# A change to a kernel

A Trainium2 kernel in raw Bass. Each change is traced through the code before it is run; then its result is given, and at the end why.

## The inputs

From the reference program:

~~~python
D_MODEL = 1024
BATCH = 1
SEQ = 512
DEPTH = 2
GRID_W = 64
ROPE_THETA = 10000.0
ATTN_HEADS = 8
ATTN_KV_HEADS = 2
ATTN_HEAD_DIM = 64
ATTN_WIDTH = ATTN_HEADS * ATTN_HEAD_DIM
KV_WIDTH = ATTN_KV_HEADS * ATTN_HEAD_DIM
Q_BLOCK = 128
CONV_CH = D_MODEL - ATTN_WIDTH
CONV_WIDTH = 31
CONV_PAD = CONV_WIDTH // 2
L0_IN = ATTN_WIDTH + 2 * KV_WIDTH + 2 * CONV_CH
RET_HEADS = 4
RET_KEY_DIM = D_MODEL // RET_HEADS
RET_VAL_DIM = 2 * RET_KEY_DIM
RET_QK_WIDTH = RET_HEADS * RET_KEY_DIM
RET_V_WIDTH = RET_HEADS * RET_VAL_DIM
L1_IN = 2 * RET_QK_WIDTH + 2 * RET_V_WIDTH
RET_CHUNK = 128
FFN_HIDDEN = -(-8 * D_MODEL // (3 * 256)) * 256
DEEPNORM_ALPHA = (2 * DEPTH) ** 0.25
DEEPNORM_BETA = (8 * DEPTH) ** -0.25
LN_EPS = 1e-5
RMS_EPS = 1e-6
kernel_name = 'hybrid_attn_conv_retention_encoder'
_drawn_inputs = setup_inputs
def setup_inputs(seed: int = 0) -> dict:
    key = jax.random.key(seed)
    ks = iter(jax.random.split(key, 40))
    def normal(shape, scale):
        return jax.random.normal(next(ks), shape, jnp.float32) * scale
    def gain(n):
        return 1.0 + normal((n,), 0.02)
    base_decay = jnp.asarray(np.log(1.0 - 2.0 ** (-5.0 - np.arange(RET_HEADS))), jnp.float32)
    d = D_MODEL
    inp = {}
    inp['x'] = normal((BATCH, SEQ, d), 1.0)
    inp['l0_w_in'] = normal((d, L0_IN), d ** -0.5)
    inp['l0_q_norm_g'] = gain(ATTN_HEAD_DIM)
    inp['l0_k_norm_g'] = gain(ATTN_HEAD_DIM)
    inp['l0_dw_w'] = normal((CONV_WIDTH, CONV_CH), CONV_WIDTH ** -0.5)
    inp['l0_dw_b'] = normal((CONV_CH,), 0.02)
    inp['l0_conv_norm_g'] = gain(CONV_CH)
    inp['l0_conv_norm_b'] = normal((CONV_CH,), 0.02)
    inp['l0_w_out'] = normal((ATTN_WIDTH + CONV_CH, d), (ATTN_WIDTH + CONV_CH) ** -0.5 * DEEPNORM_BETA)
    inp['l0_ln_mix_g'] = gain(d)
    inp['l0_ln_mix_b'] = normal((d,), 0.02)
    inp['l0_ffn_w_gate'] = normal((d, FFN_HIDDEN), d ** -0.5)
    inp['l0_ffn_w_up'] = normal((d, FFN_HIDDEN), d ** -0.5)
    inp['l0_ffn_w_down'] = normal((FFN_HIDDEN, d), FFN_HIDDEN ** -0.5 * DEEPNORM_BETA)
    inp['l0_ln_ffn_g'] = gain(d)
    inp['l0_ln_ffn_b'] = normal((d,), 0.02)
    inp['l1_w_in'] = normal((d, L1_IN), d ** -0.5)
    inp['l1_log_decay_fwd'] = base_decay * (1.0 + normal((RET_HEADS,), 0.05))
    inp['l1_log_decay_bwd'] = base_decay * (1.0 + normal((RET_HEADS,), 0.05))
    inp['l1_ret_norm_g'] = gain(RET_V_WIDTH)
    inp['l1_w_out'] = normal((RET_V_WIDTH, d), RET_V_WIDTH ** -0.5 * DEEPNORM_BETA)
    inp['l1_ln_mix_g'] = gain(d)
    inp['l1_ln_mix_b'] = normal((d,), 0.02)
    inp['l1_ffn_w_gate'] = normal((d, FFN_HIDDEN), d ** -0.5)
    inp['l1_ffn_w_up'] = normal((d, FFN_HIDDEN), d ** -0.5)
    inp['l1_ffn_w_down'] = normal((FFN_HIDDEN, d), FFN_HIDDEN ** -0.5 * DEEPNORM_BETA)
    inp['l1_ln_ffn_g'] = gain(d)
    inp['l1_ln_ffn_b'] = normal((d,), 0.02)
    return inp
def setup_inputs(seed=0):
    import zlib
    import numpy as np
    out = dict(_drawn_inputs(seed))
    spreads = {}
    factors = {'l0_q_norm_g': 8.0,
     'l0_k_norm_g': 8.0,
     'l0_dw_b': 8.0,
     'l0_conv_norm_g': 8.0,
     'l0_conv_norm_b': 8.0,
     'l1_ret_norm_g': 23.91,
     'l1_ln_mix_g': 2.69,
     'l1_ln_mix_b': 2.761,
     'l1_ln_ffn_g': 7.813,
     'l1_ln_ffn_b': 8.713}
    for name, (base, spread) in spreads.items():
        noise = np.random.default_rng([zlib.crc32(name.encode()), seed]).standard_normal(out[name].shape)
        drawn = base * np.exp(spread * noise) if base else spread * noise
        out[name] = __import__('jax').numpy.asarray(drawn.astype(out[name].dtype))
    for name, factor in factors.items():
        out[name] = (out[name] * factor).astype(out[name].dtype)
    return out
~~~

## The kernel

This version passes the check below. Parts that the changes do not touch are left out, as marked.

~~~python
from contextlib import ExitStack
import numpy as np
import concourse.bass as bass
from concourse import mybir
ALU = mybir.AluOpType
ACT = mybir.ActivationFunctionType
AX = mybir.AxisListType
F32 = mybir.dt.float32
F32R = mybir.dt.float32r
P = 128
SEQ = 512
D = 1024
TT = SEQ // P
KD = D // P
N = 512
HIDDEN = 2816
NH = HIDDEN // P
CHUNK = 2048
ALPHA = 4.0 ** 0.25
LN_EPS, RMS_EPS = 1e-5, 1e-6
# ... lines 21 to 23 left out
CT = 4
TAPS = 31
PAD = TAPS // 2
RH, RK, RV = 4, 256, 512
SPAN = 2 * SEQ - P
C_GLU = (0, 5)
# ... lines 30 to 32 left out
C_FFN0 = 11
C_DOWN0 = C_FFN0 + NH
C_RET = C_DOWN0 + NH // 2
C_OUT1 = C_RET + 6 * RH
C_FFN1 = C_OUT1 + 8
# ... lines 38 to 40 left out
SIDE_A, SIDE_B = (0, 1, 4, 5), (2, 3, 6, 7)
# ... lines 42 to 44 left out
BATCH = 4
# ... lines 46 to 53 left out
def build_encoder(nc, ins, out):
    ctx = ExitStack()
    with ctx:
        top = [-(-nc.sbuf_base // 32) * 32]
        def place(name, shape, dt, at=None):
            size = 4 * int(np.prod(shape[1:]))
            offset = top[0] if at is None else at
            if at is None:
                top[0] += -(-size // 32) * 32
            return nc.alloc_sbuf_tensor_at(name, shape, dt, offset=offset)
        x_tok = place("x_tok", [P, TT, D], F32)
# ... lines 65 to 67 left out
        raw = [place(f"raw{s}", [P, CHUNK], F32) for s in range(2)]
        w_hi = [place(f"w_hi{s}", [P, CHUNK], F32R) for s in range(2)]
# ... lines 70 to 75 stand in the diff
        qk_gain = place("qk_gain", [P, 2, HD], F32)
        rope0 = place("rope0", [P, TT, 2, HD // 2], F32)
        decay = place("decay", [P, 2, RH], F32)
        ret_gain = place("ret_gain", [P, RH * RV // P], F32)
# ... lines 80 to 85 stand in the diff
        q_ms = place("q_ms", [P, TT, HEADS], F32)
        q_scale = place("q_scale", [P, TT, HEADS], F32)
# ... lines 88 to 96 left out
        KB = 1024
# ... lines 98 to 115 left out
        z_hi = place("z_hi", [P, SEQ + 2 * PAD], F32R, xt_at + 24 * KB)
        z_lo = place("z_lo", [P, SEQ + 2 * PAD], F32R, xt_at + 28 * KB)
        zpad = place("zpad", [P, CT, SEQ + 2 * PAD], F32, work + 80 * KB)
# ... lines 119 to 140 left out
        ps = ctx.enter_context(nc.psum_tensor("ps", [P, 8, N], F32))
        def f32(ap):
            return ap.bitcast(F32)
        def sem(name):
            return ctx.enter_context(nc.semaphore(name))
# ... lines 146 to 150 left out
        out_landed = sem("out_landed")
        hi_made = sem("hi_made")
        lo_made = sem("lo_made")
        seam_lo_made = sem("seam_lo_made")
# ... lines 155 to 157 left out
        dve_own = sem("dve_own")
        stats_seen = sem("stats_seen")
# ... lines 160 to 165 stand in the diff
        resid_read = sem("resid_read")
        gate_read = sem("gate_read")
        up_read = sem("up_read")
# ... lines 169 to 171 left out
        z_made = sem("z_made")
# ... lines 173 to 179 left out
        z_hi_made = sem("z_hi_made")
        z_lo_made = sem("z_lo_made")
# ... lines 182 to 197 left out
        kT_lo_made = sem("kT_lo_made")
# ... lines 199 to 236 left out
        g_read = sem("g_read")
# ... lines 238 to 257 left out
        class Chunk:
            def __init__(self, first, turn=0, stride=2):
                self.s = first % 2
                self.first = first
                self.c = first + stride * turn
                self.nth = first // 2 + stride // 2 * turn
                self.lo = self.c + 1 - 2 * sum(first >= seam for seam in SEAMS)
        def wait_split(eng, c):
            for n, seam in enumerate(SEAMS):
                if seam <= c < seam + 2:
                    eng.wait_ge(seam_lo_made, 2 * n + c - seam + 1)
                    return
            eng.wait_ge(lo_made, Chunk(c).lo)
# ... lines 271 to 278 left out
        def make_hi(act, ch):
            act.wait_ge(raw_landed[ch.s], 16 * ch.nth + 16)
            if ch.first >= 2:
                act.wait_ge(chunk_used, ch.c - 1)
            act.activation(w_hi[ch.s][:], raw[ch.s][:], ACT.Copy).then_inc(hi_made, 1)
        def make_lo(eng, ch, made=lo_made):
            eng.wait_ge(hi_made, ch.c + 1)
            eng.tensor_tensor(w_lo[ch.s][:], raw[ch.s][:], f32(w_hi[ch.s][:]), ALU.subtract)\
               .then_inc(made, 1)
# ... lines 288 to 291 left out
        def _(sp):
# ... lines 293 to 295 left out
            for t in range(TT):
                sp.dma_start(x_tok[:, t, :], ins["x"][0, t * P:(t + 1) * P, :]).then_inc(x_landed[t], 16)
# ... lines 298 to 306 left out
            def norm_params(d, name):
                sp.dma_start(ln_gb[:, 0, :], ins[f"{name}_g"].partition_broadcast(P)).then_inc(gb_landed, 16)
                sp.dma_start(ln_gb[:, 1, :], ins[f"{name}_b"].partition_broadcast(P)).then_inc(gb_landed, 16)
            def ffn_loads(layer, c_ffn, c_down):
                for i in range(2):
                    for k, w in enumerate((gate_w[layer], up_w[layer])):
                        load(sp, Chunk(c_ffn + 2 * i + k), w[:, :, i * 256:i * 256 + 256])
                with sp.Fori(2, NH // 2) as i:
                    load(sp, Chunk(c_ffn, i), gate_w[layer][:, :, bass.ds(i * 256, 256)], looped=True)
# ... lines 316 to 322 stand in the diff
            norm_params(0, "l0_ln_mix")
# ... lines 324 to 330 stand in the diff
                    for c in range(2):
                        load(sp, Chunk(C_RET + c + 6 * h), W1[:, :, D * c + RK * h:D * c + RK * h + 256])
                for c in range(4):
                    col = 2 * D + RH * RV * (c // 2) + RV * h
                    load(sp, Chunk(C_RET + 2 + c + 6 * h), W1[:, 4 * (c % 2):4 * (c % 2) + 4, col:col + RV])
            for j in range(8):
                if j == 2:
                    sp.wait_ge(rot_made, 4 * RH)
                    norm_params(2, "l1_ln_mix")
                kt, col = 4 * (j % 4), N * (j // 4)
# ... lines 341 to 349 stand in the diff
            def mine(instruction):
                own[0] += 1
                instruction.then_inc(pool_own, 1)
                pool.wait_ge(pool_own, own[0])
            mine(nc.gpsimd.memset(ident[:], 0.0))
            mine(nc.gpsimd.affine_select(out=ident[:], in_=ident[:], compare_op=ALU.not_equal, fill=1.0,
                                         base=0, pattern=[[-1, P]], channel_multiplier=1))
            mine(nc.gpsimd.memset(minus_one[:], -1.0))
            nc.gpsimd.memset(minus_half[:], -0.5).then_inc(consts_made, 1)
            nc.gpsimd.memset(zpad[:], 0.0).then_inc(consts_made, 1)
# ... lines 360 to 362 left out
            for x in range(2):
                for out_half, (a, b) in enumerate(((0, 1), (1, 0))):
                    for in_half, table in enumerate((a, b)):
                        dims = slice(HD // 2 * in_half, HD // 2 * (in_half + 1))
# ... lines 367 to 375 stand in the diff
                    pool.wait_ge(part_tapped, n + 2)
                    if n:
                        pool.wait_ge(part_added, n)
                    nc.gpsimd.tensor_tensor(acc[:, 1, :], acc[:, 1, :], tap_part[:, n % 4, :], ALU.add)\
# ... lines 380 to 396 left out
            def diagonals(b):
                first, count = BATCH * b, min(BATCH, TAPS - BATCH * b)
# ... lines 399 to 424 left out
            def divide_outputs(n):
# ... lines 426 to 431 left out
                mine(nc.gpsimd.tensor_tensor(o, o_raw[n % 2][:, :, 0, :], o_raw[n % 2][:, :, 1, :], ALU.add))
                nc.gpsimd.tensor_tensor(o, o, row_inv[:, steps].unsqueeze(2).broadcast_to([P, GROUP, HD]), ALU.mult)\
                    .then_inc(o_divided, 1)
            for s in range(STEPS):
# ... lines 436 to 451 stand in the diff
            mine(nc.gpsimd.tensor_tensor(behind[:], ahead[:], mask[:], ALU.subtract))
            base = own[0]
            with pool.Fori(0, RH) as h:
# ... lines 455 to 459 left out
                pool.wait_ge(pool_own, base + 2 * h + 2)
                nc.gpsimd.tensor_tensor(mask[:], mask[:], mask_b[:], ALU.add).then_inc(exponent_made, 1)
                for t in range(TT):
# ... lines 463 to 471 stand in the diff
                             (qk_gain[:, 0, :], ins["l0_q_norm_g"].partition_broadcast(P)),
# ... lines 473 to 477 left out
            def xT_tile_hi(stage, t):
                for half in range(2):
                    n = 8 * stage + 2 * t + half
                    act.wait_ge(turned, n + 1)
                    nc.scalar.activation(xT_hi[:, 4 * half:4 * half + 4, t * P:(t + 1) * P],
                                         ps[:, t + 4 * half, :].rearrange("p (k c) -> p k c", c=P), ACT.Copy)\
                        .then_inc(xT_hi_made, 1)
# ... lines 485 to 490 left out
            def tap_products(count):
                ct = 1
                for k in range(tapped[0], min(tapped[0] + count, TAPS)):
                    tap = conv_par[:, ct, k:k + 1]
                    if k == 0:
                        act.wait_ge(par_landed, 16 * 6)
                        act.wait_ge(z_made, ct + 1)
                        nc.scalar.activation(acc[:, ct, :], zpad[:, ct, k:k + SEQ], ACT.Identity, scale=tap,
                                             bias=conv_par[:, ct, TAPS:TAPS + 1]).then_inc(part_tapped, 1)
# ... lines 500 to 517 left out
            def q_tile_hi(t):
                act.wait_ge(q_in_psum, t + 1)
                nc.scalar.activation(qT_hi[:, t, :, :], ps[:, SIDE_A[t], :].rearrange("p (j c) -> p j c", c=P), ACT.Copy)\
                    .then_inc(qT_hi_made, 1)
# ... lines 522 to 524 left out
            for t in range(TT):
                act.wait_ge(part_made, PM_KV + t + 1) if t < TT - 1 else act.wait_ge(chunk_used, C_KV + 1)
                nc.scalar.activation(k_sq[:, t, :], ps[:, SIDE_B[t], 0:KV * HD], ACT.Square).then_inc(k_sq_made, 1)
                nc.scalar.activation(v_parts[:, t, :, 0, :], ps[:, SIDE_B[t], KV * HD:2 * KV * HD].rearrange("p (g d) -> p g d", d=HD),
                                     ACT.Copy).then_inc(v_hi_made, 1)
# ... lines 530 to 532 left out
            for g in range(KV):
                act.wait_ge(k_in_psum, g + 1)
                for side in range(2):
                    rows = slice(HD * side, HD * side + HD)
                    nc.scalar.activation(kT_hi[rows, g, side, :], ps[rows, K_BANKS[g], :], ACT.Copy).then_inc(kT_hi_made, 1)
            tap_products(6)
            for t in range(TT):
                act.wait_ge(part_made, PM_Q + t + 1) if t < TT - 1 else act.wait_ge(chunk_used, C_Q + 2)
                nc.scalar.activation(q_sq[:, t, :], ps[:, SIDE_A[t], :], ACT.Square).then_inc(q_sq_made, 1)
                if t == 0:
                    make_hi(act, Chunk(C_GLU[1] + 1))
            tap_products(3)
            tap_products(5)
# ... lines 546 to 557 stand in the diff
                    act.wait_ge(max_made, s + 1)
                    if s >= 3:
# ... lines 560 to 565 stand in the diff
                    if u >= 3:
                        act.wait_ge(head_done, u - 2)
                    nc.scalar.activation(probT_hi[:, u % 3, :], ps[:, TURN_BANKS[u % 2], :], ACT.Copy)\
# ... lines 569 to 589 left out
                if s >= CONV_TO_FEATURES:
                    ct = s - CONV_TO_FEATURES
                    act.wait_ge(conv_back, ct + 1)
                    nc.scalar.activation(swished[:, ct, :], ps[:, BACK_BANKS[ct], :], ACT.Silu,
                                         bias=conv_par[:, ct, TAPS + 2:TAPS + 3],
                                         scale=conv_par[:, ct, TAPS + 1:TAPS + 2]).then_inc(silu_made, 1)
                    act.wait_ge(silu_made, ct + 1)
                    nc.scalar.activation(catT_hi[:, 4 + ct, :], swished[:, ct, :], ACT.Copy).then_inc(swish_hi_made, 1)
            def copy_outputs(n):
# ... lines 599 to 601 left out
                nc.scalar.activation(o_raw[n % 2][:], ps[:, OUT_BANKS[n % 2], :].rearrange("p (h c d) -> p h c d", c=2, d=HD),
                                     ACT.Copy).then_inc(o_copied, 1)
            def output_hi(t):
                act.wait_ge(o_turned, t + 1)
                nc.scalar.activation(catT_hi[:, 0:4, t * P:(t + 1) * P], ps[:, SPARE, :].rearrange("p (j c) -> p j c", c=P),
                                     ACT.Copy).then_inc(att_hi_made, 1)
            for s in range(LAST_STEP):
# ... lines 609 to 621 stand in the diff
                with act.Fori(0, NH // 2) as i:
                    for m in range(2):
                        if m == 0:
                            act.wait_ge(part_made, pm + 2 * i + 1)
                        else:
                            make_hi(act, Chunk(c_ffn + 2, i))
                            act.wait_ge(chunk_used, c_ffn + 2 * i + 1)
                        act.wait_ge(up_read, f0 + 2 * i + m + 1)
                        nc.scalar.activation(tmp[m][:], ps[:, m, :], ACT.Silu).then_inc(gate_read, 1)
                    for m in range(2):
                        act.wait_ge(up_read, f0 + 2 * i + m + 3)
                        nc.scalar.activation(hT_hi[:, bass.ds(2 * i + m, 1), :], tmp[2 + m][:].unsqueeze(1), ACT.Copy)\
                            .then_inc(h_hi_made, 1)
                    make_hi(act, Chunk(c_ffn + 3, i))
                for j in range(NH // 2 - 2):
# ... lines 637 to 645 stand in the diff
                for x, dst in ((0, rq_hi), (1, rk_hi)):
                    for half in range(2):
                        act.wait_ge(rot_made, 4 * h + 2 * x + half + 1)
                        nc.scalar.activation(dst[:, half, :], tmp[2 + half][:], ACT.Copy).then_inc(rot_hi, 1)
# ... lines 650 to 654 left out
                for t in range(TT):
                    if t < TT - 1:
                        act.wait_ge(part_made, PM_RET + 8 * h + 2 + t + 1)
                    else:
                        act.wait_ge(chunk_used, C_RET + 6 * h + 4)
                    nc.scalar.activation(rv_hi[:, t, :], ps[:, SIDE_B[t], :], ACT.Copy).then_inc(rv_hi_made, 1)
# ... lines 661 to 667 left out
                for t in range(TT):
                    if t < TT - 1:
                        act.wait_ge(part_made, PM_RET + 8 * h + 5 + t + 1)
                    else:
                        act.wait_ge(chunk_used, C_RET + 6 * h + 6)
# ... lines 673 to 676 left out
                    nc.scalar.activation(tmp[2 + t % 2][:], ps[:, SIDE_A[t], :], ACT.Silu).then_inc(g_read, 1)
                make_hi(act, Chunk(C_RET + 7, h, 6))
            for q in range(32):
# ... lines 680 to 686 left out
                nc.scalar.activation(yT_hi[:, q % 8, :], ps[:, y_bank(q), :], ACT.Copy,
# ... lines 688 to 695 stand in the diff
                n, per_turn, turn = 0, 0, 0
                def value(self):
                    return self.n + self.per_turn * self.turn if self.per_turn else self.n
            own = Own()
            def mine(instruction, wait=True):
                instruction.then_inc(dve_own, 1)
                own.n += 1
                if wait:
                    dve.wait_ge(dve_own, own.value())
            def xT_tile_lo(stage, t):
                for half in range(2):
                    n = 8 * stage + 2 * t + half
                    dve.wait_ge(xT_hi_made, n + 1)
                    spot = (slice(None), slice(4 * half, 4 * half + 4), slice(t * P, (t + 1) * P))
                    nc.vector.tensor_tensor(xT_lo[spot], ps[:, t + 4 * half, :].rearrange("p (k c) -> p k c", c=P),
                                            f32(xT_hi[spot]), ALU.subtract).then_inc(xT_lo_made, 1)
# ... lines 712 to 755 left out
            def q_tile_lo(t):
                dve.wait_ge(qT_hi_made, t + 1)
                nc.vector.tensor_tensor(qT_lo[:, t, :, :], ps[:, SIDE_A[t], :].rearrange("p (j c) -> p j c", c=P),
                                        f32(qT_hi[:, t, :, :]), ALU.subtract).then_inc(qT_lo_made, 1)
# ... lines 760 to 772 left out
            for g in range(KV):
                for side in range(2):
                    rows = slice(HD * side, HD * side + HD)
                    dve.wait_ge(kT_hi_made, 2 * g + side + 1)
                    nc.vector.tensor_tensor(kT_lo[rows, g, side, :], ps[rows, K_BANKS[g], :], f32(kT_hi[rows, g, side, :]),
                                            ALU.subtract).then_inc(kT_lo_made, 1)
            conv(7)
            for t in range(TT):
                dve.wait_ge(q_sq_made, t + 1)
                rope_tile(t, 0, SIDE_A[t], HEADS, q_roped[:, t, :], q_roped_made)
                mine(nc.vector.tensor_reduce(q_ms[:, t, :], q_sq[:, t, :].rearrange("p (h d) -> p h d", d=HD), AX.X, ALU.add))
                nc.vector.tensor_scalar(q_ms[:, t, :], q_ms[:, t, :], HD * RMS_EPS, None, ALU.add).then_inc(q_ms_made, 1)
# ... lines 785 to 797 stand in the diff
                    if h == 0:
                        dve.wait_ge(q_scale_made, t + 1)
                    dve.wait_ge(scores_made, s + 1)
# ... lines 801 to 806 stand in the diff
                    nc.vector.tensor_tensor(probT_lo[:, u % 3, :], ps[:, TURN_BANKS[u % 2], :], f32(probT_hi[:, u % 3, :]),
                                            ALU.subtract).then_inc(probT_lo_made, 1)
# ... lines 809 to 813 left out
                if s - 1 in CONV_TO_TOKENS:
                    t = CONV_TO_TOKENS.index(s - 1)
                    dve.wait_ge(conv_rstd, t + 1)
                    nc.vector.tensor_scalar(conv_norm[:, t, :], ps[:, CONV_BANK, :], moments[:, t, 0:1], rstd[:, t:t + 1],
                                            ALU.subtract, ALU.mult).then_inc(conv_normed, 1)
# ... lines 819 to 825 left out
            def variance(t, halves, made, eps):
                for i, x in enumerate(halves):
                    mine(nc.vector.bn_stats(stats[:, t, i, :], x), wait=(i == len(halves) - 1))
                if own.per_turn:
                    dve.sem_inc(stats_seen, 1)
                mine(nc.vector.bn_aggr(moments[:, t, :], stats[:, t, 0:len(halves), :]))
                nc.vector.tensor_scalar(var_eps[:, t:t + 1], moments[:, t, 1:2], eps, None, ALU.add).then_inc(made, 1)
            def output_lo(t):
                dve.wait_ge(att_hi_made, t + 1)
                nc.vector.tensor_tensor(catT_lo[:, 0:4, t * P:(t + 1) * P], ps[:, SPARE, :].rearrange("p (j c) -> p j c", c=P),
                                        f32(catT_hi[:, 0:4, t * P:(t + 1) * P]), ALU.subtract).then_inc(att_lo_made, 1)
            for s in range(LAST_STEP):
                attention_step(s)
# ... lines 839 to 867 stand in the diff
                return wait
            def swiglu(layer, c_ffn, c_down, pm):
                h0, f0 = NH * layer, (NH + 2) * layer
                dve.sem_inc(up_read, 2)
                with dve.Fori(0, NH // 2) as i:
                    make_lo(dve, Chunk(c_ffn + 2, i))
                    for m in range(2):
                        if m == 0:
# ... lines 876 to 878 left out
                        dve.wait_ge(gate_read, f0 + 2 * i + m + 3)
                        nc.vector.tensor_tensor(tmp[2 + m][:], tmp[m][:], ps[:, SIDE_A[2 + m], :], ALU.mult)\
                            .then_inc(up_read, 1)
                        dve.wait_ge(h_hi_made, h0 + 2 * i + m + 1)
                        nc.vector.tensor_tensor(hT_lo[:, bass.ds(2 * i + m, 1), :], tmp[2 + m][:].unsqueeze(1),
                                                f32(hT_hi[:, bass.ds(2 * i + m, 1), :]), ALU.subtract)\
                            .then_inc(h_lo_made, 1)
                    make_lo(dve, Chunk(c_ffn + 3, i))
                for j in range(NH // 2 - 2):
                    make_lo(dve, Chunk(c_down + j + 2))
            layer_norm(0, sums(PM_OUT0, C_FFN0 - 1))
            swiglu(0, C_FFN0, C_DOWN0, PM_FFN0)
            layer_norm(1, sums(PM_DOWN0, C_RET - 1))
            dve.sem_inc(ret_masked, FREE)
            dve.sem_inc(o_normed, FREE)
# ... lines 894 to 896 left out
            with dve.Fori(0, RH) as h:
                own.per_turn, own.turn = 16, h
                cos, sin = rope1[:, 0, :], rope1[:, 1, :]
                for x, hi, lo in ((0, rq_hi, rq_lo), (1, rk_hi, rk_lo)):
                    make_lo(dve, Chunk(C_RET + 2 + x, h, 6))
                    dve.wait_ge(chunk_used, C_RET + 6 * h + x + 1)
                    x1, x2 = ps[:, SIDE_A[2 * x], :], ps[:, SIDE_A[2 * x + 1], :]
                    for half, op in ((0, ALU.subtract), (1, ALU.add)):
                        mine(nc.vector.tensor_tensor(tmp[0][:], (cos, sin)[half], x1, ALU.mult), wait=False)
# ... lines 906 to 939 left out
                for t in range(TT):
                    dve.wait_ge(o_rstd, 4 * h + t + 1)
                    nc.vector.tensor_scalar(y_tok[:, t, bass.ds(h * RV, RV)], ps[:, SIDE_B[t], :], moments[:, t, 0:1],
                                            rstd[:, t:t + 1], ALU.subtract, ALU.mult).then_inc(o_normed, 1)
                make_lo(dve, Chunk(C_RET + 6, h, 6))
                for t in range(TT):
                    dve.wait_ge(g_read, 4 * h + t + 1 + FREE)
                    dve.wait_ge(o_normed, 4 * h + t + 1 + FREE)
                    y = y_tok[:, t, bass.ds(h * RV, RV)]
                    nc.vector.tensor_tensor(y, y, tmp[2 + t % 2][:], ALU.mult).then_inc(y_made, 1)
# ... lines 950 to 953 left out
            for q in range(32):
                kt, bank = q % 16, y_bank(q)
                dve.wait_ge(yT_hi_made, q + 1)
                nc.vector.scalar_tensor_tensor(yT_lo[:, q % 8, :], ps[:, bank, :], ret_gain[:, kt:kt + 1],
                                               f32(yT_hi[:, q % 8, :]), ALU.mult, ALU.subtract).then_inc(yT_lo_made, 1)
                if q % 4 == 3 and 7 <= q < 28:
                    make_lo(dve, Chunk(C_OUT1 + (q - 7) // 4 + 2))
# ... lines 961 to 968 stand in the diff
            layer_norm(3, sums(PM_DOWN1, N_CHUNKS - 1), turn=False)
        @block.tensor
        def _(pe):
            def product(dst, a, b, start, stop):
                nc.tensor.matmul(dst, a[0], b[0], start=start, stop=False)
                nc.tensor.matmul(dst, a[0], b[1], start=False, stop=False)
# ... lines 975 to 982 stand in the diff
                    last.then_inc(turned, 1)
            def feature_tiles(ch, banks, bank_free, tokens=slice(0, SEQ), final=True):
                hi, lo = weights(ch, KD)
                for m in range(2):
                    bank_free(m)
                    cols = slice(m * P, (m + 1) * P)
                    for k in range(KD):
                        last = product(ps[:, banks[m], tokens], (hi[:, k, cols], lo[:, k, cols]),
# ... lines 991 to 997 stand in the diff
                        if half == 0:
                            split(j)
# ... lines 1000 to 1005 stand in the diff
                    hi, lo = weights(ch, rows)
# ... lines 1007 to 1020 left out
            def out_projection(c, n, sT, ready, stage, order, before_tiles):
                def part(ch, k, row, t):
                    hi, lo = weights(ch, 2)
# ... lines 1024 to 1045 left out
                for j, t in TAIL:
                    if t == 0:
                        wait_split(pe, c + n - 2 + j)
                        for k in range(2):
                            ready(2 * (n - 2 + j) + k)
                    for k in range(2):
                        last = part(Chunk(c + n - 2 + j), k, 2 * (n - 2 + j) + k, t)
                    if t == TT - 1:
# ... lines 1054 to 1065 stand in the diff
                turn(0, t)
            first_tiles(0, [Chunk(0), Chunk(1)], lambda j: wait_split(pe, j), lambda j, m: None)
            token_tiles([Chunk(C_KV)], SIDE_B, KD, 256, lambda t: None)
# ... lines 1069 to 1076 left out
            token_tiles([Chunk(C_Q), Chunk(C_Q + 1)], SIDE_A, 4, N, lambda t: pe.wait_ge(z_made, 2) if t == 0 else None,
                        k_transposes)
            def q_transposes(t):
                pe.wait_ge(q_roped_made, 2 * t + 2)
                for j in range(4):
                    last = nc.tensor.transpose(ps[:, SIDE_A[t], j * P:(j + 1) * P], q_roped[:, t, j * P:(j + 1) * P], ident[:])
                last.then_inc(q_in_psum, 1)
            wait_split(pe, C_GLU[1])
            feature_tiles(Chunk(C_GLU[1]), SIDE_B[0:2], lambda m: None)
# ... lines 1086 to 1094 stand in the diff
                    if s < 2:
                        pe.wait_ge(qT_lo_made, s + 1)
# ... lines 1097 to 1102 left out
                if 0 <= u < STEPS:
# ... lines 1104 to 1106 left out
                    if u == 1:
                        pe.wait_ge(z_made, 4)
# ... lines 1109 to 1178 left out
                           lambda row: pe.wait_ge(swish_lo_made, row - 3) if row >= 4 else None, 1,
                           ((0, 1), (2,), (3,)), before_tiles)
# ... lines 1181 to 1187 stand in the diff
                        pe.wait_ge(lo_made, ch.lo)
                        feature_tiles(ch, SIDE_A[2 * j:2 * j + 2], lambda m: pe.wait_ge(read, f0 + 2 * i + m + 1))
                out_projection(c_down, NH // 2, (hT_hi, hT_lo), lambda row: pe.wait_ge(h_lo_made, h0 + row + 1), stage,
# ... lines 1191 to 1202 stand in the diff
                for kt in range(TT):
# ... lines 1204 to 1208 left out
                for kt in range(TT):
                    pe.wait_ge(sT_lo_made, 4 * h + kt + 1)
                    for t in range(TT):
                        tok = slice(t * P, (t + 1) * P)
                        last = product(ps[:, SIDE_B[t], :], (sT_hi[:, kt % 2, tok], sT_lo[:, kt % 2, tok]),
                                       (rv_hi[:, kt, :], rv_lo[:, kt, :]), kt == 0, kt == TT - 1)
                        if kt == TT - 1:
                            last.then_inc(o_made, 1)
# ... lines 1217 to 1222 stand in the diff
                elif q == 2:
                    pe.wait_ge(g_read, 4 * RH + FREE)
                if q < RH * TT and q % TT == 0:
                    pe.wait_ge(y_made, 4 * (q // TT + 1))
                if q == 20:
                    pe.wait_ge(resid_read, TT)
# ... lines 1229 to 1234 left out
            def y_part(q, t):
                ch, k, tok = Chunk(C_OUT1 + q // 4), q % 4, slice(t * P, (t + 1) * P)
                hi, lo = weights(ch, 4)
# ... lines 1238 to 1256 left out
            for j, t in TAIL:
                if t == 0:
                    wait_split(pe, C_FFN1 - 2 + j)
# ... lines 1260 to 1262 left out
                if t == TT - 1:
# ... lines 1264 to 1271 stand in the diff
    row, col = (t // GRID_W).astype(np.float32), (t % GRID_W).astype(np.float32)
# ... lines 1273 to 1306 left out
~~~

## The check

Each version is built for the chip and then run in the instruction-level simulator with its race detector on. The run must end, and the outputs must be finite and agree with the reference within bounds. A version can fail by a data race, a semaphore race, a deadlock, NaN or inf, wrong values, a read of memory that it has not written, or a refusal by the build. The simulator fills memory that was never written with NaN and refuses most reads of bytes that still belong to an earlier tile. The race detector takes semaphore waits and drains, with what follows from them, as order. Queue order serves between TensorE's matmuls and transposes, except in the row-tile case below; on another engine it does not order a compute instruction's write after an earlier compute instruction's read, whatever the distance. It also counts as data races, when nothing orders them, two engines on one PSUM bank and 32-partition quadrant, reads included; two matmuls from different row tiles of one tiling mode into one bank and quadrant; and two Pool instructions in which different Q7 cores both read or both write the same 16 partitions, the cores being counted from each operand's start partition. A wait on an engine's compute instruction covers its earlier compute instructions. Most reads of SBUF or PSUM bytes last written under another tensor's name are refused, padding included.

## Change 1, to the kernel above

~~~diff
--- before.py
+++ after.py
@@ -70,6 +70,7 @@
         w_lo = [place(f"w_lo{s}", [P, CHUNK], F32R) for s in range(2)]
         gb_at = top[0]
         ln_gb = place("ln_gb", [P, 2, D], F32)
+        tmp_at = top[0]
         tmp = [place(f"tmp{i}", [P, N], F32) for i in range(4)]
         ident = place("ident", [P, P], F32)
         conv_par = place("conv_par", [P, CT, TAPS + 3], F32)
@@ -80,6 +81,10 @@
         minus_half = place("minus_half", [P, 16], F32)
         minus_one = place("minus_one", [P, GROUP], F32)
         stats = place("stats", [P, TT, 2, 6], F32)
+        squares = place("squares", [P, D], F32, tmp_at)
+        x_sum = place("x_sum", [P, TT, 2], F32)
+        x_mean = place("x_mean", [P, TT], F32)
+        minus_mean = place("minus_mean", [P, TT], F32)
         moments = place("moments", [P, TT, 2], F32)
         var_eps = place("var_eps", [P, TT], F32)
         rstd = place("rstd", [P, TT], F32)
@@ -160,6 +165,7 @@
         turned = sem("turned")
         xT_hi_made = sem("xT_hi_made")
         xT_lo_made = sem("xT_lo_made")
+        mean_made = sem("mean_made")
         var_made = sem("var_made")
         rstd_made = sem("rstd_made")
         x_normed = sem("x_normed")
@@ -316,7 +322,7 @@
                     load(sp, Chunk(c_ffn + 1, i), up_w[layer][:, :, bass.ds(i * 256, 256)], looped=True)
                 for j in range(NH // 2):
                     if j == 2:
-                        sp.wait_ge(x_normed, 4 * (2 * layer + 1))
+                        sp.wait_ge(x_normed, 8 * (2 * layer + 1))
                         norm_params(2 * layer + 1, f"l{layer}_ln_ffn")
                     load(sp, Chunk(c_down + j), down_w[layer][:, 2 * j:2 * j + 2, :])
             sp.wait_ge(conv_turned, TT)
@@ -324,7 +330,7 @@
             ffn_loads(0, C_FFN0, C_DOWN0)
             for c in range(2):
                 load(sp, Chunk(C_RET + c), W1[:, :, D * c:D * c + 256])
-            sp.wait_ge(x_normed, 4 * 2)
+            sp.wait_ge(x_normed, 8 * 2)
             sp.dma_start(rope1[:], ins["rope1"]).then_inc(rope1_landed, 16)
             for h in range(RH):
                 if h:
@@ -341,9 +347,11 @@
                 load(sp, Chunk(C_OUT1 + j), WO1[:, kt:kt + 4, col:col + N])
             ffn_loads(1, C_FFN1, C_DOWN1)
             for t in range(TT):
-                sp.wait_ge(x_normed, 4 * 3 + t + 1)
-                sp.dma_start(out[0, t * P:(t + 1) * P, :], x_tok[:, t, :]).then_inc(out_landed, 16)
-            sp.wait_ge(out_landed, 16 * TT)
+                for half in range(2):
+                    sp.wait_ge(x_normed, 8 * 3 + 2 * t + half + 1)
+                    sp.dma_start(out[0, t * P:(t + 1) * P, N * half:N * half + N], x_tok[:, t, N * half:N * half + N])\
+                        .then_inc(out_landed, 16)
+            sp.wait_ge(out_landed, 16 * 2 * TT)
         @block.gpsimd
         def _(pool):
             own = [0]
@@ -367,9 +375,6 @@
                         nc.gpsimd.tensor_tensor(rope_gain[:, :, x, out_half, dims], rope0[:, :, table, :],
                                                 qk_gain[:, x, dims].unsqueeze(1).broadcast_to([P, TT, HD // 2]), ALU.mult)\
                             .then_inc(rope_gain_made, 1)
-            def lo_at_seam(c):
-                for k in range(2):
-                    make_lo(pool, Chunk(c + k), seam_lo_made)
             added = [0]
             def add_taps(count):
                 for n in range(added[0], min(added[0] + count, TAPS - 1)):
@@ -436,16 +441,21 @@
                 attention_step(s)
             for n in (STEPS // GROUP - 2, STEPS // GROUP - 1):
                 divide_outputs(n)
-            def norm_rstd(d):
-                for t in range(TT):
-                    pool.wait_ge(var_made, 4 * d + t + 1)
-                    nc.gpsimd.tensor_tensor(rstd[:, t:t + 1], var_eps[:, t:t + 1], minus_half[:, 0:1], ALU.pow)\
-                        .then_inc(rstd_made, 1)
-            norm_rstd(0)
-            lo_at_seam(C_FFN0)
-            norm_rstd(1)
-            lo_at_seam(C_RET)
-            pool.wait_ge(x_normed, 4 * 2)
+            def norm_rstd(d, t):
+                pool.wait_ge(var_made, 4 * d + t + 1)
+                mine(nc.gpsimd.tensor_scalar(var_eps[:, t:t + 1], var_eps[:, t:t + 1], LN_EPS, None, ALU.add))
+                nc.gpsimd.tensor_tensor(rstd[:, t:t + 1], var_eps[:, t:t + 1], minus_half[:, 0:1], ALU.pow)\
+                    .then_inc(rstd_made, 1)
+            def seam(d, c):
+                norm_rstd(d, 0)
+                norm_rstd(d, 1)
+                make_lo(pool, Chunk(c), seam_lo_made)
+                norm_rstd(d, 2)
+                make_lo(pool, Chunk(c + 1), seam_lo_made)
+                norm_rstd(d, 3)
+            seam(0, C_FFN0)
+            seam(1, C_RET)
+            pool.wait_ge(x_normed, 8 * 2)
             mine(nc.gpsimd.iota(mask[:], pattern=[[1, SPAN]], base=-(SEQ - P), channel_multiplier=-1,
                                 allow_small_or_imprecise_dtypes=True))
             mine(nc.gpsimd.tensor_scalar(ahead[:], mask[:], 0.0, None, ALU.max))
@@ -463,9 +473,9 @@
                     pool.wait_ge(o_var, 4 * h + t + 1)
                     nc.gpsimd.tensor_tensor(rstd[:, t:t + 1], var_eps[:, t:t + 1], minus_half[:, 0:1], ALU.pow)\
                         .then_inc(o_rstd, 1)
-            norm_rstd(2)
-            lo_at_seam(C_FFN1)
-            norm_rstd(3)
+            seam(2, C_FFN1)
+            for t in range(TT):
+                norm_rstd(3, t)
         @block.scalar
         def _(act):
             for dst, src in ((conv_par[:], ins["conv_par"]),
@@ -546,12 +556,13 @@
             for t in range(2):
                 q_tile_hi(t)
             tap_products(TAPS)
+            for t in range(2, TT):
+                q_tile_hi(t)
             glu_sigmoids(1)
             act.preload_act_table(ACT.Exp)
-            for t in range(2, TT):
-                q_tile_hi(t)
-            act.wait_ge(z_made, 4)
-            nc.scalar.activation(z_hi[:], zpad[:, 3, :], ACT.Copy).then_inc(z_hi_made, 1)
+            def z_tile_hi():
+                act.wait_ge(z_made, 4)
+                nc.scalar.activation(z_hi[:], zpad[:, 3, :], ACT.Copy).then_inc(z_hi_made, 1)
             def attention_step(s):
                 if s < STEPS:
                     t, h = s // HEADS, s % HEADS
@@ -560,6 +571,8 @@
                         act.wait_ge(prob_turned, s - 2)
                     nc.scalar.activation(tmp[s % 3][:], ps[:, SCORE_BANKS[s % 2], :], ACT.Exp, bias=neg_max[:, s:s + 1],
                                          scale=q_scale[:, t, h:h + 1], accum_out=row_sum[:, s:s + 1]).then_inc(exp_made, 1)
+                if s == 0:
+                    z_tile_hi()
                 u = s - 2
                 if 0 <= u < STEPS:
                     act.wait_ge(prob_turned, u + 1)
@@ -609,13 +622,22 @@
                 attention_step(s)
             copy_outputs(STEPS // GROUP - 1)
             output_hi(TT - 1)
-            def seam(stage, c):
-                for t in range(TT):
-                    xT_tile_hi(stage, t)
-                    if t == 1:
-                        make_hi(act, Chunk(c))
-                    if t == 2:
-                        make_hi(act, Chunk(c + 1))
+            def variance(d, t):
+                act.wait_ge(mean_made, 4 * d + t + 1)
+                nc.scalar.activation(squares[:], x_tok[:, t, :], ACT.Square, bias=minus_mean[:, t:t + 1], scale=D ** -0.5,
+                                     accum_out=var_eps[:, t:t + 1]).then_inc(var_made, 1)
+                act.wait_ge(var_made, 4 * d + t + 1)
+            def seam(d, c):
+                variance(d, 0)
+                variance(d, 1)
+                make_hi(act, Chunk(c))
+                xT_tile_hi(d + 1, 0)
+                variance(d, 2)
+                xT_tile_hi(d + 1, 1)
+                make_hi(act, Chunk(c + 1))
+                variance(d, 3)
+                xT_tile_hi(d + 1, 2)
+                xT_tile_hi(d + 1, 3)
             def swiglu(layer, c_ffn, c_down, pm):
                 g0, f0 = NH * layer, (NH + 2) * layer
                 act.sem_inc(gate_read, 2)
@@ -637,9 +659,9 @@
                     make_hi(act, Chunk(c_down + j + 2))
             for j in range(2):
                 make_hi(act, Chunk(C_OUT0 + 2 + j))
-            seam(1, C_FFN0)
+            seam(0, C_FFN0)
             swiglu(0, C_FFN0, C_DOWN0, PM_FFN0)
-            seam(2, C_RET)
+            seam(1, C_RET)
             act.sem_inc(g_read, FREE)
             with act.Fori(0, RH) as h:
                 make_hi(act, Chunk(C_RET + 2, h, 6))
@@ -688,8 +710,10 @@
                                      scale=ret_gain[:, kt:kt + 1]).then_inc(yT_hi_made, 1)
                 if q % 4 == 3 and 7 <= q < 28:
                     make_hi(act, Chunk(C_OUT1 + (q - 7) // 4 + 2))
-            seam(3, C_FFN1)
+            seam(2, C_FFN1)
             swiglu(1, C_FFN1, C_DOWN1, PM_FFN1)
+            for t in range(TT):
+                variance(3, t)
         @block.vector
         def _(dve):
             class Own:
@@ -785,13 +809,9 @@
                 if t == 0:
                     make_lo(dve, Chunk(C_GLU[1] + 1))
             conv(4)
-            for t in range(2):
+            for t in range(TT):
                 q_tile_lo(t)
             glu_products(1)
-            for t in range(2, TT):
-                q_tile_lo(t)
-            dve.wait_ge(z_hi_made, 1)
-            nc.vector.tensor_tensor(z_lo[:], zpad[:, 3, :], f32(z_hi[:]), ALU.subtract).then_inc(z_lo_made, 1)
             def attention_step(s):
                 if s < STEPS:
                     t, h = s // HEADS, s % HEADS
@@ -801,6 +821,9 @@
                     mine(nc.vector.tensor_reduce(row_max[:, s:s + 1], ps[:, SCORE_BANKS[s % 2], :], AX.X, ALU.max))
                     nc.vector.tensor_scalar(neg_max[:, s:s + 1], row_max[:, s:s + 1], q_scale[:, t, h:h + 1], -1.0,
                                             ALU.mult, ALU.mult).then_inc(max_made, 1)
+                if s == 1:
+                    dve.wait_ge(z_hi_made, 1)
+                    nc.vector.tensor_tensor(z_lo[:], zpad[:, 3, :], f32(z_hi[:]), ALU.subtract).then_inc(z_lo_made, 1)
                 u = s - 3
                 if 0 <= u < STEPS:
                     dve.wait_ge(probT_hi_made, u + 1)
@@ -839,29 +862,38 @@
             output_lo(TT - 1)
             for j in range(2):
                 make_lo(dve, Chunk(C_OUT0 + 2 + j))
+            def add_residual(t, half, made=None):
+                cols = slice(N * half, N * half + N)
+                added = nc.vector.scalar_tensor_tensor(x_tok[:, t, cols], x_tok[:, t, cols], ALPHA, ps[:, t + 4 * half, :],
+                                                       ALU.mult, ALU.add, accum_out=x_sum[:, t, half:half + 1])
+                if made is not None:
+                    added.then_inc(made, 1)
+                else:
+                    mine(added, wait=(half == 1))
             def layer_norm(d, tile_sums, halves=(0, 1), turn=True):
-                def first(t):
+                for t in range(TT):
                     tile_sums(t)
                     for half in halves:
-                        cols = slice(N * half, N * half + N)
-                        mine(nc.vector.scalar_tensor_tensor(x_tok[:, t, cols], x_tok[:, t, cols], ALPHA,
-                                                            ps[:, t + 4 * half, :], ALU.mult, ALU.add), wait=(half == 1))
-                    variance(t, [x_tok[:, t, 0:N], x_tok[:, t, N:D]], var_made, LN_EPS)
-                def second(t):
+                        add_residual(t, half)
+                    sums = x_sum[:, t, 0:1], x_sum[:, t, 1:2]
+                    nc.vector.tensor_scalar(minus_mean[:, t:t + 1], *sums, -D ** -1.5, ALU.add, ALU.mult).then_inc(mean_made, 1)
+                    mine(nc.vector.tensor_scalar(x_mean[:, t:t + 1], *sums, 1 / D, ALU.add, ALU.mult))
                     if t == 0:
                         dve.wait_ge(gb_landed, 32 * (d + 1))
+                    for half in range(2):
+                        cols = slice(N * half, N * half + N)
+                        mine(nc.vector.scalar_tensor_tensor(ps[:, t + 4 * half, :], x_tok[:, t, cols], x_mean[:, t:t + 1],
+                                                            ln_gb[:, 0, cols], ALU.subtract, ALU.mult), wait=(half == 1))
+                    if turn and t >= 2:
+                        xT_tile_lo(d + 1, t - 2)
                     dve.wait_ge(rstd_made, 4 * d + t + 1)
-                    mine(nc.vector.scalar_tensor_tensor(x_tok[:, t, :], x_tok[:, t, :], moments[:, t, 0:1], ln_gb[:, 0, :],
-                                                        ALU.subtract, ALU.mult))
-                    nc.vector.scalar_tensor_tensor(x_tok[:, t, :], x_tok[:, t, :], rstd[:, t:t + 1], ln_gb[:, 1, :],
-                                                   ALU.mult, ALU.add).then_inc(x_normed, 1)
-                for t in range(TT):
-                    first(t)
-                    second(t)
-                    if turn and t:
-                        xT_tile_lo(d + 1, t - 1)
+                    for half in range(2):
+                        cols = slice(N * half, N * half + N)
+                        nc.vector.scalar_tensor_tensor(x_tok[:, t, cols], ps[:, t + 4 * half, :], rstd[:, t:t + 1],
+                                                       ln_gb[:, 1, cols], ALU.mult, ALU.add).then_inc(x_normed, 1)
                 if turn:
-                    xT_tile_lo(d + 1, TT - 1)
+                    for t in range(TT - 2, TT):
+                        xT_tile_lo(d + 1, t)
             def sums(pm, c_last):
                 def wait(t):
                     dve.wait_ge(part_made, pm + t + 1) if t < TT - 1 else dve.wait_ge(chunk_used, c_last + 1)
@@ -961,8 +993,7 @@
                 if q == 19:
                     for t in range(TT):
                         sums(PM_OUT1A, C_OUT1 + 3)(t)
-                        nc.vector.scalar_tensor_tensor(x_tok[:, t, 0:N], x_tok[:, t, 0:N], ALPHA, ps[:, t, :],
-                                                       ALU.mult, ALU.add).then_inc(resid_read, 1)
+                        add_residual(t, 0, resid_read)
             dve.wait_ge(resid_read, TT)
             layer_norm(2, sums(PM_OUT1B, C_FFN1 - 1), halves=(1,))
             swiglu(1, C_FFN1, C_DOWN1, PM_FFN1)
@@ -975,8 +1006,9 @@
                 return nc.tensor.matmul(dst, a[1], b[0], start=False, stop=stop)
             def weights(ch, k):
                 return tuple(w[ch.s][:].rearrange("p (k n) -> p k n", k=k) for w in (w_hi, w_lo))
-            def turn(stage, t):
+            def turn(stage, t, ready=lambda half: None):
                 for half in range(2):
+                    ready(half)
                     for k in range(4):
                         last = nc.tensor.transpose(ps[:, t + 4 * half, k * P:(k + 1) * P],
                                                    x_tok[:, t, (4 * half + k) * P:(4 * half + k + 1) * P], ident[:])
@@ -991,7 +1023,7 @@
                                        (xT_hi[:, k, tokens], xT_lo[:, k, tokens]), k == 0, k == KD - 1)
                     if final:
                         last.then_inc(chunk_used if m else part_made, 1)
-            def first_tiles(stage, chunks, split, bank_free):
+            def first_tiles(stage, chunks, split, bank_free, turns=lambda t: None):
                 for half in range(2):
                     pe.wait_ge(xT_lo_made, 8 * stage + 4 * half + 4)
                     for j, ch in enumerate(chunks):
@@ -1000,6 +1032,8 @@
                         feature_tiles(ch, SIDE_A[2 * j:2 * j + 2],
                                       (lambda m, j=j: bank_free(j, m)) if half == 0 else (lambda m: None),
                                       slice(half * SEQ // 2, (half + 1) * SEQ // 2), half == 1)
+                        if half == 0:
+                            turns(2 + j)
             def token_tiles(chunks, banks, rows, cols, bank_free, after_first=lambda: None):
                 for j, ch in enumerate(chunks):
                     pe.wait_ge(lo_made, ch.lo)
@@ -1054,12 +1088,14 @@
                         last.then_inc(chunk_used, 1)
                     elif j:
                         last.then_inc(part_made, 1)
-                if stage is not None:
-                    for t in range(TT):
-                        turn_when_normed(stage, t)
+                    early_turns(stage, j, t)
+            def early_turns(stage, j, t):
+                if stage is not None and (j, t) == (0, 3):
+                    turn_when_normed(stage, 0)
+                elif stage is not None and (j, t) == (1, 3):
+                    turn_when_normed(stage, 1)
             def turn_when_normed(stage, t):
-                pe.wait_ge(x_normed, 4 * (stage - 1) + t + 1)
-                turn(stage, t)
+                turn(stage, t, lambda half: pe.wait_ge(x_normed, 8 * (stage - 1) + 2 * t + half + 1))
             pe.wait_ge(pool_own, 2)
             for t in range(TT):
                 pe.wait_ge(x_landed[t], 16)
@@ -1086,9 +1122,8 @@
             for t in range(2):
                 q_transposes(t)
             wait_split(pe, C_GLU[1] + 1)
-            feature_tiles(Chunk(C_GLU[1] + 1), SIDE_B[2:4], lambda m: pe.wait_ge(kT_lo_made, 4) if m == 0 else None)
-            for t in range(2, TT):
-                q_transposes(t)
+            feature_tiles(Chunk(C_GLU[1] + 1), SIDE_B[2:4],
+                          lambda m: [q_transposes(t) for t in range(2, TT)] if m else pe.wait_ge(kT_lo_made, 4))
             def attention_step(s):
                 if s < STEPS:
                     t, h = s // HEADS, s % HEADS
@@ -1181,7 +1216,8 @@
             def swiglu(layer, c_ffn, c_down, stage):
                 h0, f0 = NH * layer, (NH + 2) * layer
                 first_tiles(2 * layer + 1, [Chunk(c_ffn), Chunk(c_ffn + 1)], lambda j: wait_split(pe, c_ffn + j),
-                            lambda j, m: pe.wait_ge((gate_read, up_read)[j], f0 + m + 1))
+                            lambda j, m: pe.wait_ge((gate_read, up_read)[j], f0 + m + 1),
+                            lambda t: turn_when_normed(2 * layer + 1, t))
                 with pe.Fori(1, NH // 2) as i:
                     for j, read in enumerate((gate_read, up_read)):
                         ch = Chunk(c_ffn + j, i)
@@ -1191,12 +1227,10 @@
                                ((2, 3), (0, 1)),
                                lambda tiles: pe.wait_ge(up_read, f0 + NH + 2) if tiles == (0, 1) else None)
             swiglu(0, C_FFN0, C_DOWN0, 2)
-            for j in range(2):
-                wait_split(pe, C_RET + j)
-            with pe.Fori(0, RH) as h:
-                chunks = [Chunk(C_RET + j, h, 6) for j in range(2)]
-                first_tiles(2, chunks, lambda j: pe.wait_ge(lo_made, chunks[j].lo),
-                            lambda j, m: pe.wait_ge(g_read, 4 * h + 2 * j + m + 1))
+            def queries_and_keys(h, split, turns=lambda t: None):
+                first_tiles(2, [Chunk(C_RET + j, h, 6) for j in range(2)], split,
+                            lambda j, m: pe.wait_ge(g_read, 4 * h + 2 * j + m + 1), turns)
+            def rest_of_head(h):
                 token_tiles([Chunk(C_RET + 2, h, 6), Chunk(C_RET + 3, h, 6)], SIDE_B, 4, N,
                             lambda t: pe.wait_ge(o_normed, 4 * h + t + 1))
                 pe.wait_ge(rot_lo, 4 * h + 4)
@@ -1217,6 +1251,11 @@
                     if kt < TT - 1:
                         last.then_inc(sT_used, 1)
                 token_tiles([Chunk(C_RET + 4, h, 6), Chunk(C_RET + 5, h, 6)], SIDE_A, 4, N, lambda t: None)
+            queries_and_keys(0, lambda j: wait_split(pe, C_RET + j), lambda t: turn_when_normed(2, t))
+            with pe.Fori(0, RH - 1) as h:
+                rest_of_head(h)
+                queries_and_keys(h + 1, lambda j: pe.wait_ge(lo_made, Chunk(C_RET + j, h + 1, 6).lo))
+            rest_of_head(RH - 1)
             def turn_y(q):
                 if q == 0:
                     pe.wait_ge(o_normed, 4 * RH + FREE)
@@ -1264,8 +1303,7 @@
                     last.then_inc(chunk_used, 1)
                 elif j:
                     last.then_inc(part_made, 1)
-            for t in range(TT):
-                turn_when_normed(3, t)
+                early_turns(3, j, t)
             swiglu(1, C_FFN1, C_DOWN1, None)
 def rope_tables():
     t = np.arange(SEQ)
~~~

### Trace

1. Hunks in order.
- Placement: `tmp_at` marks `tmp[0]`; `squares` [P,1024] lies over `tmp[0]` and `tmp[1]`; new `x_sum`, `x_mean`, `minus_mean`.
- Semaphore `mean_made`. `x_normed` now counts 8 per norm, in half rows.
- SP: waits rescaled; output goes out in eight half-row DMAs.
- Pool: `lo_at_seam` removed; `norm_rstd(d, t)` gains a `mine(...)` eps add in place on `var_eps`; `seam` interleaves rstd and `make_lo`.
- ACT: `q_tile_hi` for 2 and 3 moves before the sigmoids; the z split moves into step 0; new `variance` and `seam`.
- DVE: z_lo moves to step 1; `add_residual` accumulates sums; the norm's intermediate goes to PSUM banks t and t+4.
- PE: per-half turns, some inside the TAIL and inside `first_tiles`; q transposes 2 and 3 move between two feature tiles; the retention loop is rotated.

2. Arithmetic. `minus_mean` = (s0+s1)·(-D^-1.5) = -mean·D^-0.5. ACT squares x·D^-0.5 + minus_mean and sums it, giving Σ(x-mean)²/D, the variance. Pool adds LN_EPS and raises to -0.5. DVE forms (x-mean)·g, then ·rstd + b. The values agree with the former norm.

3. Does `squares` clobber live `tmp` data? At norm 1, the Silu results in `tmp[0..1]` were read by DVE multiplies; ACT writes `squares` only after `act.wait_ge(mean_made, ...)`, a later DVE instruction. Successive ACT writes are separated by `act.wait_ge(var_made, 4 * d + t + 1)`. In retention, DVE writes `tmp[0]` after its wait on `rstd_made` for t = 3, which follows `var_made`. `squares` is never read, and `tmp` is rewritten under its own name before reads. No conflict.

4. x_tok and PSUM. ACT reads `x_tok` in `variance`; DVE overwrites it after `dve.wait_ge(rstd_made, 4 * d + t + 1)`. For half 0 PE waits x_normed 8(stage-1)+2t+1 and writes bank t, while DVE may still use bank t+4. Different banks, so no collision. Half 1 waits one more. Fp32 PSUM writes from DVE are legal, and each instruction has one PSUM tensor input at most.

5. Does the new turn order block? Turn 0 sits at TAIL (0,3) and turn 1 at (1,3). The TAIL list is not printed; turn 0 needs part (1,0) already issued, which that order must supply. Given that, DVE t=0 needs mean, `variance(d, 0)` and Pool's first rstd, none of which needs the turn. ACT then reaches `make_hi(act, Chunk(c))`, needing chunk c-2 used, incremented at (0,3) before the turn. `make_hi` for c+1 needs chunk c-1 used, at (1,3). Pool's `make_lo` calls follow these. DVE t=2 runs `xT_tile_lo(0)` after ACT tile 0. PE turns 2 and 3 inside `first_tiles`: banks 2/6 and 3/7, while features go to 0,1,4,5. Half 0 asks for xT_lo_made 8·stage+4, tiles 0 and 1, which come at DVE t=2 and t=3. No cycle on the printed lines.

6. Early waits. `queries_and_keys(h+1)` uses chunks C_RET+j at turn h+1 and g_read 4(h+1)+2j+m+1, the same sequence as the unrotated loop: head 0, then three trips, then `rest_of_head(3)`. Balanced. q transposes 2 and 3 go to banks 4 and 5 while the feature tiles use 6 and 7. The z split: `z_hi_made` at ACT step 0, DVE waits it at step 1; PE's first use is in a part left out, around u == 1.

7. x_sum. In the q == 19 block `add_residual(t, 0, resid_read)` is followed by `dve.wait_ge(resid_read, TT)`; the other half uses `mine` with a wait. Sums are ordered before their reads. `mean_made` is not waited by DVE, but DVE's next instruction is `x_mean`'s `mine`, whose wait covers the earlier instruction.

8. Pool's `mine`. It does `own[0] += 1`, `then_inc(pool_own, 1)` and `pool.wait_ge(pool_own, own[0])`. Is `own[0]` equal to the true count wherever the new call stands? For `seam(0, ...)` and `seam(1, ...)` all earlier increments are straight-line Python, so each wait names its own increment. Four calls apiece.

9. Then `base = own[0]` and `with pool.Fori(0, RH) as h:`, with `pool.wait_ge(pool_own, base + 2 * h + 2)` in the body. The loop raises `pool_own` by 2 per trip: base+2 at h=0, base+6 at h=2, base+8 at h=3. The Python body is traced once. Lines 455 to 459 are left out; whether they raised by hand or by `mine`, `own[0]` grows by 0 or 2, not 8, unless an explicit correction is there. The printed tail after the loop goes straight from `.then_inc(o_rstd, 1)` to `seam(2, C_FFN1)` with no correction. Before the change no `mine` stood after this loop, so none was needed.

10. Follow d=2, t=0 with `own[0]` = base. The eps add increments to base+9 on completion, but the wait is `pool_own >= base+1`, already true at base+8. The pow is then issued with nothing between:
`nc.gpsimd.tensor_scalar(var_eps[:, t:t + 1], ...)` writes, and `nc.gpsimd.tensor_tensor(rstd[:, t:t + 1], var_eps[:, t:t + 1], minus_half[:, 0:1], ALU.pow)` reads the same 4 bytes per partition. At t=1 the wait is base+2 with the true target base+10, again no order. Through d=3, t=3 it is base+8 against base+16. With `own[0]` = base+2 the same holds for the first calls.

11. Does anything else order the pair? `var_made` was waited before the add; no wait or drain lies between add and pow. Each Q7 core would handle its own partitions in sequence, so values may come out right; the Trainium skill's GPSIMD Engine Reference warns only about cross-core reads there. But the check counts order by semaphore waits and drains, and grants queue order only to TensorE; the kernel waits for its own Pool results throughout. The pair therefore stands as an unordered write then read on `var_eps`, on every schedule.

12. Remaining: `var_eps` reuse across norms is ordered through `rstd_made` and `mean_made`. SP's final wait is 16·2·TT = 128 for eight DMAs, correct.

13. Weighing. The surest fault is the stale Pool count after the retention loop: the read of `var_eps` by the pow in `seam(2, C_FFN1)` is not ordered after the eps add. The unseen TAIL order leaves a small chance of deadlock, and an unseen correction in lines 455 to 459 would leave a pass. The forecast is a data race on `var_eps` at the third norm.

Verdict before the run: it fails with a data race (chance of passing: 17 in 100).

### Result

The version deadlocked.

~~~text
DeadlockException: Deadlock detected!
simulate(): machine quiescent with 60 timeline(s) still parked — deadlock:
  core 0 I-1163: parked on SemWait { wait: SyncWait { sync_type: semaphore, id: 118, ant_name: Some("turned"), wait_mode: sem_ge_imm, wait_value: Some(13), wait_reg: None }, receive_overhead_ns: 8 }
  core 0 I-2254: parked on SemWait { wait: SyncWait { sync_type: semaphore, id: 119, ant_name: Some("xT_hi_made"), wait_mode: sem_ge_imm, wait_value: Some(13), wait_reg: None }, receive_overhead_ns: 7 }
  core 0 I-4460: parked on SemWait { wait: SyncWait { sync_type: semaphore, id: 126, ant_name: Some("gate_read"), wait_mode: sem_ge_imm, wait_value: Some(1), wait_reg: None }, receive_overhead_ns: 29 }
[cut]
~~~

## Trying a fix

ACT waits for `turned` 13, tile 2 of stage 1 in `xT_tile_hi`; DVE waits for `xT_hi_made` 13, the same tile; PE waits for `gate_read` 1, its first bank in `first_tiles`. The rest is cut. `turns(2 + j)` set this off: turn 2 now follows that bank wait, but `act.sem_inc(gate_read, 2)` stands in ACT's `swiglu`, behind the `seam` that needs turn 2. Turn 3 and `up_read` close the same ring through DVE's `layer_norm`, and `g_read` does at C_RET. The credits must precede the norms; `xT_lo_made` 8·stage+4 already frees banks 0, 1, 4, 5. Bringing the credits forward keeps the early turns. Hidden behind it, step 9's stale Pool count needs base + 2·RH.

~~~diff
--- before.py
+++ after.py
@@ -474,4 +474,5 @@
                     nc.gpsimd.tensor_tensor(rstd[:, t:t + 1], var_eps[:, t:t + 1], minus_half[:, 0:1], ALU.pow)\
                         .then_inc(o_rstd, 1)
+            own[0] = base + 2 * RH
             seam(2, C_FFN1)
             for t in range(TT):
@@ -641,5 +642,4 @@
             def swiglu(layer, c_ffn, c_down, pm):
                 g0, f0 = NH * layer, (NH + 2) * layer
-                act.sem_inc(gate_read, 2)
                 with act.Fori(0, NH // 2) as i:
                     for m in range(2):
@@ -660,8 +660,9 @@
             for j in range(2):
                 make_hi(act, Chunk(C_OUT0 + 2 + j))
+            act.sem_inc(gate_read, 2)
             seam(0, C_FFN0)
             swiglu(0, C_FFN0, C_DOWN0, PM_FFN0)
+            act.sem_inc(g_read, FREE)
             seam(1, C_RET)
-            act.sem_inc(g_read, FREE)
             with act.Fori(0, RH) as h:
                 make_hi(act, Chunk(C_RET + 2, h, 6))
@@ -711,4 +712,5 @@
                 if q % 4 == 3 and 7 <= q < 28:
                     make_hi(act, Chunk(C_OUT1 + (q - 7) // 4 + 2))
+            act.sem_inc(gate_read, 2)
             seam(2, C_FFN1)
             swiglu(1, C_FFN1, C_DOWN1, PM_FFN1)
@@ -901,5 +903,4 @@
             def swiglu(layer, c_ffn, c_down, pm):
                 h0, f0 = NH * layer, (NH + 2) * layer
-                dve.sem_inc(up_read, 2)
                 with dve.Fori(0, NH // 2) as i:
                     make_lo(dve, Chunk(c_ffn + 2, i))
@@ -919,4 +920,5 @@
                 for j in range(NH // 2 - 2):
                     make_lo(dve, Chunk(c_down + j + 2))
+            dve.sem_inc(up_read, 2)
             layer_norm(0, sums(PM_OUT0, C_FFN0 - 1))
             swiglu(0, C_FFN0, C_DOWN0, PM_FFN0)
@@ -996,4 +998,5 @@
                         add_residual(t, 0, resid_read)
             dve.wait_ge(resid_read, TT)
+            dve.sem_inc(up_read, 2)
             layer_norm(2, sums(PM_OUT1B, C_FFN1 - 1), halves=(1,))
             swiglu(1, C_FFN1, C_DOWN1, PM_FFN1)
~~~

PE finds its credits before it needs turns 2 and 3, so all three rings open. Totals stay the same, and each layer 1 credit comes well after the increments of layer 0. Bank reuse now rests on `xT_lo_made`, which covers the reads by ACT and DVE. The Pool count assumes two increments per trip, as the printed wait implies. A hidden race in parts left out is the main remaining risk, so a pass is likelier than not. Chance of passing: 74 in 100.

The patched version passed the check.

The pass confirms the cure for the deadlock. It does not test the hunk for Pool's count alone, and the patched version was not run on a chip. The early turns stay. "The credits must precede the norms" is too strong: each has to precede only its engine's wait for turn 2 or 3, so inside `seam`, before `xT_tile_hi(d + 1, 2)`, would do for ACT. Two increments per Pool trip rests partly on left-out lines.

## Why change 1 failed

The rule comes from the code and the message: a queue parked on a wait does not reach its later instructions, a one-off `sem_inc` included. Before the change all four turns of a stage were queued on PE ahead of the waits in `first_tiles`, so ACT and DVE could finish the norm and then give their credits late. A chip would hang too; the Trainium skill's "Debugging Trainium Hangs" lists unsatisfiable semaphore waits as a cause.

The trace in hindsight. Step 5 failed: "PE turns 2 and 3 inside `first_tiles`", then "No cycle on the printed lines". It compared banks but never placed `bank_free` before `turns(2 + j)`, nor asked where `gate_read` first rises. The removed per-tile turns and the unchanged `act.sem_inc(gate_read, 2)` after `seam` were printed.

Step 6 called head 0's `g_read` waits balanced without noticing that its credit followed `seam(1, C_RET)`, which now needs PE's later turns. Step 13 tied deadlock only to the TAIL order.

The stale Pool count of steps 9 to 11 looks like a real second fault, but no run showed it: the deadlock stops the kernel before the third norm, so step 13 also ranked it wrongly. The patched version does not have it if the loop raises `pool_own` by two per trip, since `own[0] = base + 2 * RH` then makes each later wait name its own increment.

To carry over. When a producer's work is moved behind a wait on its own queue, find the increment that meets that wait, one-off `sem_inc` credits included, and check that the engine issuing it need not first wait, directly or through another engine, for the moved work.
